# A change to a kernel

A Trainium2 kernel in raw Bass. Each change is traced through the code before it is run; then its result is given, and at the end why.

## The inputs

From the reference program:

~~~python
D_MODEL = 1024
BATCH = 1
SEQ = 256
DEPTH = 2
DEC_BATCH = 8
DEC_SEQ = 4
PAST_LEN = 2048
PAGE_SIZE = 128
N_MIXERS = 2
N_GLA_LAYERS = (DEPTH + 1) // 2
N_MLSTM_LAYERS = DEPTH // 2
N_DENSE_LAYERS = (DEPTH + 1) // 2
N_MOE_LAYERS = DEPTH // 2
QK_W = D_MODEL // 2
V_W = D_MODEL
GLA_HEADS = 4
GLA_DK = QK_W // GLA_HEADS
GLA_DV = V_W // GLA_HEADS
GLA_RANK = 16
GLA_TAU = 16.0
GLA_IN = 2 * QK_W + 2 * V_W + GLA_RANK
MLSTM_HEADS = 8
MLSTM_DK = QK_W // MLSTM_HEADS
MLSTM_DV = V_W // MLSTM_HEADS
GATE_CAP = 15.0
FORGET_BIAS = 3.0
MLSTM_IN = 2 * QK_W + 2 * V_W + 2 * MLSTM_HEADS
CHUNK = 64
D_FF = 2816
N_EXPERTS = 8
TOP_K = 2
D_FF_EXPERT = 3584
EPS = 1e-6
F32 = jnp.float32
kernel_name = 'gla_mlstm_hybrid_moe_decode_step'
~~~

The reference program's inputs, by name, type and shape:

~~~text
x_prompt: float32 [1, 256, 1024]
x_sample: float32 [8, 4, 1024]
state_gla_S: float32 [1, 8, 4, 128, 256]
state_mlstm_C: float32 [1, 8, 8, 64, 128]
state_mlstm_n: float32 [1, 8, 8, 64]
state_mlstm_m: float32 [1, 8, 8]
norm_mix: float32 [2, 1024]
norm_ffn: float32 [2, 1024]
norm_final: float32 [1024]
gla_w_in: float32 [1, 1024, 3088]
gla_w_a2: float32 [1, 16, 512]
gla_b_a: float32 [1, 512]
gla_g_norm: float32 [1, 4, 256]
gla_w_out: float32 [1, 1024, 1024]
mlstm_w_in: float32 [1, 1024, 3088]
mlstm_b_gate: float32 [1, 16]
mlstm_g_norm: float32 [1, 8, 128]
mlstm_w_out: float32 [1, 1024, 1024]
ffn_w_gu: float32 [1, 1024, 5632]
ffn_w_down: float32 [1, 2816, 1024]
moe_w_router: float32 [1, 1024, 8]
moe_b_router: float32 [1, 8]
moe_w_gu: float32 [1, 8, 1024, 7168]
moe_w_down: float32 [1, 8, 3584, 1024]
~~~

## The kernel

This version passes the check below. Parts that the changes do not touch are left out, as marked.

~~~python
from contextlib import ExitStack
import concourse.bass as bass
from concourse import mybir
F32 = mybir.dt.float32
F32R = mybir.dt.float32r
I32 = mybir.dt.int32
U32 = mybir.dt.uint32
ALU = mybir.AluOpType
ACT = mybir.ActivationFunctionType
AX_X = mybir.AxisListType.X
P = 128
D = 1024
KT = D // P
NP_, NB, NS = 256, 8, 4
NSM = NB * NS
T = NP_ + NSM
L = 128
NC = NP_ // L
TT = 3
TS = [(0, P), (P, P), (NP_, NSM)]
QK = 512
GH, GDV = 4, 256
MH, MDV = 8, 128
# ... lines 24 to 29 left out
CAP = 96
MORE = 5
ITEMS = NE + MORE + 1
SLOT = 2048
# ... lines 34 to 47 left out
WIDE = 512
STEPS = FE // WIDE
HALF = KT // 2
PER = 6 * STEPS
# ... lines 52 to 57 stand in the diff
        uses[name] = (bank, turns[bank])
        turns[bank] += 1
# ... lines 60 to 62 left out
    for layer in range(2):
# ... lines 64 to 109 left out
        else:
# ... lines 111 to 115 left out
            for hf in range(2):
# ... lines 117 to 123 stand in the diff
            use(l + f"up{c}b", 7)
# ... lines 125 to 127 left out
        use(l + "o2", 4)
# ... lines 129 to 150 stand in the diff
                base = 0 if (f % 2 == 0) else 4
# ... lines 152 to 171 left out
def trunk_kernel(nc, ins, outs):
    uses, static_turns = bank_plan()
    (y_p, y_s, S_p, C_p, n_p, m_p, S_s, C_s, n_s, m_s) = outs
    h_rows = nc.dram_tensor("h_rows", [ROWS, D], F32, kind="Internal").ap()
    x_rows = nc.dram_tensor("x_rows", [ROWS, D], F32, kind="Internal").ap()
    with ExitStack() as ctx:
        def sb(name, shape, dt=F32):
            return ctx.enter_context(nc.sbuf_tensor(name, shape, dt))
        def sem(name):
            return ctx.enter_context(nc.semaphore(name))
# ... lines 182 to 189 left out
        psum = [ctx.enter_context(nc.psum_tensor(f"bank{b}", [P, 512], F32)) for b in range(8)]
        ident = sb("ident", [P, P])
        ones = sb("ones", [P, P])
        before = sb("before", [P, P])
        causal = sb("causal", [P, P])
        causal_s = sb("causal_s", [NSM, NSM])
        batch_of = sb("batch_of", [3 * NSM, NB])
# ... lines 197 to 219 left out
        eb = sb("eb", [P, 4, NC + NB])
# ... lines 221 to 224 left out
        m_chunk = sb("m_chunk", [MH, 3, NC + NB])
# ... lines 226 to 229 left out
        n_turned = par_rows[0:4 * (NB + 1), :]
# ... lines 231 to 253 left out
        with nc.sbuf_tensor("work", [P, WORK], F32) as work_mem:
            work = work_mem
        with nc.sbuf_tensor("work_split", [P, WORK], F32R) as work_split_mem:
            work_split = work_split_mem
        def area(at, *dims, rows_=P, of=None):
            n = 1
            for d in dims:
                n *= d
            v = (work if of is None else of)[0:rows_, at:at + n]
            if len(dims) == 2:
                v = v.rearrange("p (a b) -> p a b", a=dims[0])
            if len(dims) == 3:
                v = v.rearrange("p (a b c) -> p a b c", a=dims[0], b=dims[1])
            return v
# ... lines 268 to 271 left out
        kend = area(3456, 4, T)
        t1 = area(4608, 4, T)
        t2 = area(5760, 4, T)
        o0 = area(4608, 8, T)
        sq0 = area(2304, 8, T)
        gate_r = area(6912, 8, T)
# ... lines 278 to 296 stand in the diff
        S0 = area(16000, 2, GH, GDV)
# ... lines 298 to 305 left out
        num = area(0, MH, T)
        sq1 = area(4608, MH, T)
        mh_hi = area(12288, KT, T, of=work_split)
        mh_lo = area(14592, KT, T, of=work_split)
        mw_hi = [area(at, SLOT, of=work_split) for at in (16896, 18944, 20992)]
        mw_hi1 = [area(at, SLOT, of=work_split) for at in (8960, 16896, 18944, 20992, 16896, 18944, 20992, 16896)]
        cand_v = area(24112, 2 * TT + 1, 2, NE)
# ... lines 313 to 322 stand in the diff
        ffg = area(6336, 2, T)
# ... lines 324 to 326 left out
        def es(name, shape, dt=F32):
            return expert_mem.enter_context(nc.sbuf_tensor(name, shape, dt))
# ... lines 329 to 334 left out
        for n, a in enumerate((aT_hi, aT_lo)):
            at = 3 * WIDE + n * 4 * CAP
# ... lines 337 to 359 left out
        p_zero = sem("p_zero")
# ... lines 361 to 381 left out
        osq_added = sem("osq_added")
# ... lines 383 to 390 left out
        qg_ready = sem("qg_ready")
# ... lines 392 to 397 stand in the diff
        v3hi_ready = sem("v3hi_ready")
# ... lines 399 to 406 stand in the diff
# ... lines 407 to 427 left out
        norm_ready = sem("norm_ready")
        n_new_ready = sem("n_new_ready")
        prompt_S_stored = sem("prompt_S_stored")
# ... lines 431 to 435 left out
        g_loaded = sem("g_loaded")
# ... lines 437 to 470 left out
# ... lines 471 to 477 stand in the diff
            return ring[:, s * SLOT:(s + 1) * SLOT], s
# ... lines 479 to 483 left out
        def full(name):
            b, k = uses[name]
            return bank_full[b], k + 1
        def copied(name):
            b, k = uses[name]
            return bank_free[b], k + 1
# ... lines 490 to 644 left out
        def _(gp):
# ... lines 646 to 695 left out
# ... lines 696 to 723 stand in the diff
                    n = (KT - 1) * (i - 1) + kt
                    gp.tensor_tensor(hT[:, 0, :], hT[:, 0, :], hT[:, kt, :], ALU.add).then_inc(sq_added, 1)
# ... lines 726 to 731 stand in the diff
                for a in range(2):
                    gp.dma_start(Cs[b][64 * a:64 * a + 64], by_half(ins["state_mlstm_C"][0, b], a))\
                        .then_inc(S_loaded[b], 16)
            gp.wait_ge(*full("Fw7"))
# ... lines 736 to 738 left out
# ... lines 739 to 768 stand in the diff
# ... lines 769 to 828 left out
        def _(pe):
            taken = [0]
            def begin(name):
                b, k = uses[name]
                if k:
                    pe.wait_ge(bank_free[b], k)
                return psum[b]
            def end(mm, name):
                mm.then_inc(bank_full[uses[name][0]], 1)
# ... lines 838 to 856 left out
            def norm(i, name):
                bk = begin(name)
                for kt in range(KT):
                    pe.wait_ge(sq_ready, KT * i + kt + 1)
                    mm = pe.matmul(bk[:, 0:T], ones[:, :], hT[:, kt, :], start=(kt == 0), stop=(kt == KT - 1))
                end(mm, name)
                normed[0] = i // 2
# ... lines 864 to 993 left out
                qk_tile("L0", "q", m)
# ... lines 995 to 998 left out
            qk_tile("L0", "k", 0)
# ... lines 1000 to 1004 left out
                qk_tile("L0", "k", m)
# ... lines 1006 to 1021 left out
                    r_tile("L0", 0)
# ... lines 1023 to 1026 left out
            def norm_row(l, h):
                bk = begin(f"{l}nb{h}")
                end(pe.matmul(bk[:, 0:T], head_row[:, h, :], row_parts[:, :], start=True, stop=True), f"{l}nb{h}")
            def update(l, c):
                for half, x in enumerate("ab"):
                    name = f"{l}up{c}{x}"
                    bk = begin(name)
                    for h in range(2):
                        g = 2 * half + h
# ... lines 1036 to 1051 stand in the diff
                    bk = begin(name)
                    for m in range(per):
                        g = per * half + m
                        mm = pe.matmul(bk[:, m * n:(m + 1) * n], v_tok[0:n, tt, g * P:(g + 1) * P], scores(g),
# ... lines 1056 to 1061 stand in the diff
                for half, x in enumerate("ab"):
# ... lines 1063 to 1069 left out
                pe.wait_ge(*copied(f"L0kt{tt}"))
# ... lines 1071 to 1077 stand in the diff
            own_part(1, P, lambda g: P0[:, 1, g // 2, :], ["L0o1a", "L0o1b"])
# ... lines 1079 to 1117 stand in the diff
            for c in range(FBLK):
# ... lines 1119 to 1148 left out
            qk_tile("L1", "q", 0)
            norm_of_sum(2, "L1ss")
            for m in range(1, 4):
                qk_tile("L1", "q", m)
# ... lines 1153 to 1160 left out
                qk_tile("L1", "k", m)
# ... lines 1162 to 1225 left out
            r_tile("L1", 0)
# ... lines 1227 to 1238 left out
            r_tile("L1", 1)
# ... lines 1240 to 1255 left out
            r_tile("L1", 2)
# ... lines 1257 to 1267 left out
            r_tile("L1", 3)
            def own_samples():
                pe.wait_ge(*copied("L1sc2"))
                own_part(2, NSM, lambda g: P1s[:, g, :], ["L1o2"])
                den_own(2, NP_, NSM, P1s)
                pe.wait_ge(norm_ready, NC + 1)
                for g in range(MH):
                    mm = pe.matmul(den[0:MH, NP_:T], head_col[:, g, :], qn[:, g, :], start=False, stop=True, skip_group_check=True)
                end(mm, "L1den")
# ... lines 1277 to 1282 stand in the diff
            inter = begin("L1in0")
# ... lines 1284 to 1315 stand in the diff
                    token_tile(kt)
# ... lines 1317 to 1322 left out
            for s in range(TT):
                n = TT - s
                mm = pe.matmul(bk[:, (s + 1) * NE:(TT + 1) * NE].rearrange("p (a e) -> p a e", a=n), ones[:, :],
                               chosen[:, s, :].unsqueeze(1).broadcast_to([P, n, NE]), start=False, stop=(s == TT - 1),
                               skip_group_check=True)
# ... lines 1328 to 1442 left out
        def _(ac):
# ... lines 1444 to 1448 left out
            def take(name):
                b, k = uses[name]
                ac.wait_ge(bank_full[b], k + 1)
                return psum[b]
            def free(ins_, name):
                ins_.then_inc(bank_free[uses[name][0]], 1)
# ... lines 1455 to 1460 left out
            def norm(i, name, source, readers, dst, late=1, between=(), inside={}):
# ... lines 1462 to 1478 left out
            def first_bits(g, n):
                raw, hi, _ = split_parts(g, n)
                i = PART_AT[g] + n
# ... lines 1482 to 1487 stand in the diff
                i = GATE_AT[l] + n
                ac.wait_ge(slot_loaded[i % EARLY_RING], 16 * (i // EARLY_RING + 1))
                if n >= 2:
                    ac.wait_ge(*full(f"L{l}r{2 * n - 3}"))
                ac.activation(hi, raw, ACT.Copy).then_inc(gatehi_ready, 1)
            def normed_hi(l, kts):
                for kt in kts:
                    ac.wait_ge(h_ready, KT * l + kt + 1)
                    ac.activation(th_hi[kt], hT[:, kt, :], ACT.Copy).then_inc(thi_ready, 1)
            def out_bits(l, n):
# ... lines 1498 to 1507 stand in the diff
            def gated_hi(l, o, tiles_):
                for g in tiles_:
                    ac.wait_ge(*copied(f"L{l}nb{g if l else g // 2}"))
                    ac.activation(o_hi[l][:, g, :], o[:, g, :], ACT.Copy).then_inc(ohi_ready, 1)
# ... lines 1512 to 1514 left out
            def values(l, after):
                for s in range(D // COLS):
# ... lines 1517 to 1521 left out
                    ac.activation(v_tok[0:NSM, 2, cols], bk[0:NSM, 0:COLS], ACT.Copy)
                    ac.activation(v3[:, cols], bk[0:STACK, 0:COLS], ACT.Copy).then_inc(v3hi_ready, 1)
# ... lines 1524 to 1534 stand in the diff
                if tt < 2:
                    for half, x in enumerate("ab"):
# ... lines 1537 to 1582 left out
            ac.activation(t1[:, :, :], cum[:, :, :], ACT.Exp, bias=zero, scale=-1 / TAU).then_inc(dec_ready, 1)
            first_bits(0, 6)
            def prepare_gates(l, s):
                if s < 2:
                    normed_hi(l, range(4 * s, 4 * s + 4))
                if s in (1, 2):
                    gate_bits(l, s - 1)
            values("L0", lambda s: prepare_gates(0, s))
# ... lines 1591 to 1632 stand in the diff
                if f % 2:
                    first_bits(1, f + 2)
# ... lines 1635 to 1665 left out
            ac.activation(k3_1[:, :], kz[0:STACK, NC, :], ACT.Copy).then_inc(k3hi_ready, 1)
# ... lines 1667 to 1670 left out
# ... lines 1671 to 1700 stand in the diff
            out_bits(1, 1)
# ... lines 1702 to 1793 left out
        def _(ve):
# ... lines 1795 to 1799 left out
            def take(name):
                b, k = uses[name]
                ve.wait_ge(bank_full[b], k + 1)
                return psum[b]
            def free(ins_, name):
                ins_.then_inc(bank_free[uses[name][0]], 1)
# ... lines 1806 to 1808 left out
            def stt(out, a, s, b, op0, op1):
                return ve.scalar_tensor_tensor(out=out, in0=a, scalar=s, in1=b, op0=op0, op1=op1)
# ... lines 1811 to 1822 left out
            def norm(i, name):
                free(ve.tensor_scalar(rbc[:, 0, :], take(name)[:, 0:T], 1.0 / D, EPS, ALU.mult, ALU.add), name)
                ve.wait_ge(inv_ready, i + 1)
                polish(rbc[:, 0, :], rbc[:, 1, :], rbc[:, 0, :],
                       lambda ins_: ins_.then_inc(rbc_ready, 1))
                ve.wait_ge(rbc_ready, i + 1)
# ... lines 1829 to 1858 left out
            def gate_lo(l, n):
                raw, hi, lo = gate_parts(l, n)
                ve.wait_ge(gatehi_ready, 4 * l + n + 1)
                ve.tensor_tensor(lo, raw, hi.bitcast(F32), ALU.subtract).then_inc(gatelo_ready, 1)
# ... lines 1863 to 1867 left out
            def out_lo(l, n):
                raw, hi, lo = out_parts(l, n)
                ve.wait_ge(outhi_ready, D // COLS * l + n + 1)
                ve.tensor_tensor(lo, raw, hi.bitcast(F32), ALU.subtract).then_inc(outlo_ready, 1)
# ... lines 1872 to 1951 left out
            value_tile("L0", 0)
            value_tile("L0", 1)
# ... lines 1954 to 1960 left out
            value_tile("L0", 2)
            ve.wait_ge(dec_ready, 5)
            ve.tensor_tensor(k0[:, :, :], k0[:, :, :], t1[:, :, :], ALU.mult).then_inc(qg_ready, 1)
            value_tile("L0", 3)
            values_lo("L0", 0, 0)
            mixer_lo(0, N_QKV - 1)
            value_tile("L0", 4)
            normed_lo(0, range(0, 4))
            values_lo("L0", 0, 1)
            value_tile("L0", 5)
            normed_lo(0, range(4, KT))
            gate_lo(0, 0)
            value_tile("L0", 6)
            values_lo("L0", 0, 2)
            value_tile("L0", 7)
# ... lines 1976 to 1986 left out
                    free(ve.tensor_tensor(P0s, bk, over_heads(causal_s[:, :], GH), ALU.mult), "L0sc2")
# ... lines 1988 to 1991 left out
            for c in range(NC):
# ... lines 1993 to 2003 left out
                if c == 0:
                    ve.wait_ge(*full("L0sc2"))
# ... lines 2006 to 2025 stand in the diff
            step(ve.tensor_tensor(rows[:, 2, :], rows[:, 2, :], rows[:, 1, :], ALU.mult))
            stt(row_parts[0:MH, :], rows[:, 2, :], 1.5, rows[:, 1, :], ALU.add, ALU.mult)
            step(stt(rows[:, 0, :], rows[:, 2, :], 1.5, rows[:, 1, :], ALU.add, ALU.mult))
# ... lines 2029 to 2034 stand in the diff
# ... lines 2035 to 2039 left out
            for m in range(KT):
# ... lines 2041 to 2052 stand in the diff
                for f in (f0, f0 + 1):
# ... lines 2054 to 2109 left out
            def both(out, x, y, op):
                for t0, t1_, c0, n in ((0, NP_, 0, NC), (NP_, T, NC, NB)):
                    w = (t1_ - t0) // n
                    ins_ = ve.tensor_tensor(rows[:, out, t0:t1_].rearrange("p (c t) -> p c t", c=n),
# ... lines 2114 to 2139 left out
                value_tile("L1", m)
            values_lo("L1", D // COLS, 0)
            mixer_lo(2, N_QKV - 1)
            value_tile("L1", 3)
            value_tile("L1", 4)
            normed_lo(1, range(0, 4))
            values_lo("L1", D // COLS, 1)
            value_tile("L1", 5)
# ... lines 2148 to 2163 left out
                    value_tile("L1", 6)
                    gate_lo(1, 0)
            values_lo("L1", D // COLS, 2)
            value_tile("L1", 7)
# ... lines 2168 to 2228 left out
            def add_memory(C, bk, half):
                v = bk[:, :].rearrange("p (j a v) -> p j a v", j=2, a=2)
                for a in range(2):
                    r = slice(64 * a, 64 * a + 64)
                    o = C[r, 2 * half:2 * half + 2, :]
                    ins_ = ve.tensor_tensor(o, o, v[r, :, a, :], ALU.add)
                return ins_
            for c in range(NC):
# ... lines 2237 to 2247 left out
                ve.tensor_tensor(n_cols[:, (c + 1) % 2].rearrange("p (j a) m -> p j a m", a=2),
                                 head_col[:, :, :].rearrange("p (j a) m -> p j a m", a=2),
                                 n_st[(c + 1) % 2].unsqueeze(2).unsqueeze(3).broadcast_to([P, 4, 2, MH]), ALU.mult)\
# ... lines 2251 to 2269 stand in the diff
                    ve.memset(slot_gate[:, :], 0.0).then_inc(pad_zero, 1)
                    step(ve.memset(lg[:, :, :], 0.0))
                    step(ve.memset(chosen[:, :, :], 0.0))
# ... lines 2273 to 2285 stand in the diff
                cols = slice(kt * P, (kt + 1) * P)
                ve.tensor_tensor(h_tok[:, 0:2, cols], x_acc[:, 0:2, cols], g_ffn[:, cols].unsqueeze(1).broadcast_to([P, 2, P]), ALU.mult)
                ve.tensor_tensor(h_tok[0:NSM, 2, cols], x_acc[0:NSM, 2, cols], g_ffn[0:NSM, cols], ALU.mult).then_inc(hg_ready, 1)
# ... lines 2289 to 2291 left out
            ve.wait_ge(g_loaded, 16)
# ... lines 2293 to 2454 left out
    arrays, ins, outs = {}, {}, []
# ... lines 2456 to 2458 left out
        ins[name] = nc.dram_tensor(f"in_{name}_dram", a.shape, _mybir.dt.from_np(a.dtype), kind="ExternalInput").ap()
# ... lines 2460 to 2464 left out
~~~

## The check

Each version is built for the chip and then run in the instruction-level simulator with its race detector on. The run must end, and the outputs must be finite and agree with the reference within bounds. A version can fail by a data race, a semaphore race, a deadlock, NaN or inf, wrong values, a read of memory that it has not written, or a refusal by the build. The simulator fills memory that was never written with NaN and refuses most reads of bytes that still belong to an earlier tile. The race detector takes semaphore waits and drains, with what follows from them, as order. Queue order serves between TensorE's matmuls and transposes, except in the row-tile case below; on another engine it does not order a compute instruction's write after an earlier compute instruction's read, whatever the distance. It also counts as data races, when nothing orders them, two engines on one PSUM bank and 32-partition quadrant, reads included; two matmuls from different row tiles of one tiling mode into one bank and quadrant; and two Pool instructions in which different Q7 cores both read or both write the same 16 partitions, the cores being counted from each operand's start partition. A wait on an engine's compute instruction covers its earlier compute instructions. Most reads of SBUF or PSUM bytes last written under another tensor's name are refused, padding included.

## Change 1, to the kernel above

~~~diff
--- before.py
+++ after.py
@@ -52,6 +52,8 @@
 WORK = 24576
 STACK = 3 * NSM
 BIG = 1024.0
+S_TURN = (6, 7, 0, 1, 2, 5, 3, 4)
+S_FIRST = 6
 def bank_plan():
     uses, turns = {}, [0] * 8
     def use(name, bank):
@@ -117,7 +119,7 @@
                 use(f"L1sc1{hf}", 3 + hf)
             use("L1db2", 5)
             use("L1sc2", 3)
-        for m in range(4):
+        for m in range(2 if layer == 0 else 4):
             pj(f"r{m}")
         for c in range(NC):
             use(l + f"up{c}a", 6)
@@ -129,22 +131,37 @@
         if layer == 1:
             use("L1den", 3)
             use("L1nt", 5)
-        use(l + "in0", 0)
         if layer == 0:
-            use(l + "in1", 1)
-        for b in range(NB):
-            pair = (6, 7) if b % 2 == 0 else (2, 3) if layer == 0 else (1, 2)
-            use(l + f"us{b}a", pair[0])
-            use(l + f"us{b}b", pair[1])
-        use(l + "r4", 0)
-        use(l + "ns", 5)
-        use(l + "r5", 1)
-        for h in range(GH if layer == 0 else MH):
-            use(l + f"nb{h}", (2, 0, 1)[h % 3])
-        use(l + "r6", 6)
-        use(l + "r7", 7)
-        for m in range(8):
-            use(l + f"w{m}", 3 + m % 5)
+            use("L0r2", 1)
+            use("L0in0", 0)
+            for p in range(NB):
+                for x, bank in zip("ab", ((6, 7), (2, 3))[p % 2]):
+                    use(f"L0us{p}{x}", bank)
+            use("L0r3", 1)
+            use("L0r4", 0)
+            use("L0ns", 5)
+            use("L0r5", 1)
+            use("L0r6", 4)
+            for h, bank in enumerate((0, 1, 0, 4)):
+                if h == 2:
+                    use("L0r7", 5)
+                use(f"L0nb{h}", bank)
+            for m, bank in enumerate((1, 5, 0, 4, 2, 3, 6, 7)):
+                use(f"L0w{m}", bank)
+        else:
+            use("L1in0", 0)
+            for p in range(NB):
+                use(f"L1us{p}", (6, 7, 1, 2)[p % 4])
+            use("L1r4", 0)
+            use("L1r5", 3)
+            use("L1ns", 5)
+            use("L1r6", 6)
+            for h in range(MH):
+                if h == 3:
+                    use("L1r7", 7)
+                use(f"L1nb{h}", (0, 5, 3)[h % 3])
+            for m in range(8):
+                use(f"L1w{m}", 3 + m % 5)
         if layer == 0:
             use("Fss", 3)
             for f in range(FFT):
@@ -278,19 +295,21 @@
         v_tok = area(9216, TT, D)
         kz = area(12288, NC + 1, QK)
         v3 = area(23552, D, rows_=STACK, of=work_split)
-        kb = area(9216, 2, QK, rows_=STACK, of=work_split)
+        v3_all = area(23552, D, of=work_split)
+        kb = area(9216, 2, QK, of=work_split)
+        kb1 = area(9216, 2, 2 * QK, of=work_split)
         k3_0 = area(3456, QK, rows_=STACK, of=work_split)
         qm0_mem = area(1152, NB * (GH * NSM + NS))
         qm0 = qm0_mem[:, 0:NB * GH * NSM].rearrange("p (b h t) -> p b h t", b=NB, h=GH)
         vT = [area(6912 + (NP_ + STACK) * n, NP_ + STACK) for n in range(4)]
         kx = area(8448, 4, STACK)
         rowx = area(8832, 2, STACK, rows_=MH)
-        o_tok0 = area(2304, D, rows_=NSM)
+        o_tok0 = area(2304, GDV)
         Ss = [area(at, GH, GDV) for at in (18048, 19072, 20096, 21120, 22144, 13824, 14848, 17024)]
         k3_1 = area(22528, QK, rows_=STACK, of=work_split)
         qm1_mem = area(4608, NB * (MH * NSM + NS))
         qm1 = qm1_mem[:, 0:NB * MH * NSM].rearrange("p (b g t) -> p b g t", b=NB, g=MH)
-        o_tok1 = area(10240, 4 * MDV, rows_=2 * NSM)
+        o_tok1 = area(12288, 2 * MDV)
         Cs = [area(18176 + 512 * b, 4, MDV) for b in range(NB)]
         P0 = area(14848, 2, GH, P)
         P0s = area(14848 + 1024, GH, NSM, rows_=NSM)
@@ -313,10 +332,10 @@
         picked = area(23552, 2 * TT + 1, MORE, 2 * NE)
         squares = area(6912, TT, D)
         g_ffn = area(23552, D)
-        out_hi = [[area(at, SLOT, of=work_split) for at in spots] for spots in ((10240, 20992, 18944, 16896), (14592, 12544, 10496, 20736))]
+        out_hi = [[area(at, SLOT, of=work_split) for at in spots] for spots in ((10240, 16896, 18944, 6912), (14592, 12544, 10496, 20736))]
         o_hi = [area(at, KT, T, of=work_split) for at in (0, 2304)]
         o_lo = [area(at, KT, T, of=work_split) for at in (2304, 4608)]
-        fw_hi = [area(at, SLOT, of=work_split) for at in (6912, 8960, 16896)]
+        fw_hi = [area(at, SLOT, of=work_split) for at in (8960, 16896, 6912)]
         ffa_hi = area(0, FFT, T, of=work_split)
         ffa_lo = [area(11296 + T * f if f < 3 else 18944 + T * (f - 3), T, of=work_split) for f in range(FFT)]
         h_hi, h_lo = mh_hi, mh_lo
@@ -392,6 +411,7 @@
         kend_ready = sem("kend_ready")
         S_loaded = [sem(f"S_loaded{b}") for b in range(NB)]
         S_stored = sem("S_stored")
+        S_last = sem("S_last")
         kb_ready = sem("kb_ready")
         kx_ready = sem("kx_ready")
         rowx_stacked = sem("rowx_stacked")
@@ -399,8 +419,7 @@
         k3hi_ready = sem("k3hi_ready")
         k3_ready = sem("k3_ready")
         qm_ready = sem("qm_ready")
-        inter_read = sem("inter_read")
-        C_scaled = sem("C_scaled")
+        own_done = sem("own_done")
         osq_ready = sem("osq_ready")
         mean_ready = sem("mean_ready")
         rowx_ready = sem("rowx_ready")
@@ -471,7 +490,7 @@
         N_CONST = 42
         N_FIRST = 5
         N_SMALL = 16 * 20
-        S_DONE = 16 * NB
+        S_DONE = 16 * S_FIRST
         C_DONE = S_DONE + 32 * NB
         def slot(i):
             s = i % EARLY_RING
@@ -696,28 +715,44 @@
             def load_S(b):
                 gp.dma_start(Ss[b], ins["state_gla_S"][0, b].rearrange("h k v -> k h v")).then_inc(S_loaded[b], 16)
             gp.wait_ge(*full("L0vt7"))
+            gp.memset(v3_all[STACK:P, :].bitcast(F32), 0.0).then_inc(p_zero, 1)
+            gp.wait_ge(p_zero, 1)
             gp.memset(P0[L // 2:P, :, :, 0:L // 2], 0.0).then_inc(p_zero, 1)
             for b in range(6):
                 load_S(b)
             gp.wait_ge(*full("L0o1b"))
             load_S(6)
+            gp.wait_ge(p_zero, 2)
+            gp.memset(kb[STACK:P, :, :].bitcast(F32), 0.0).then_inc(p_zero, 1)
+            gp.wait_ge(p_zero, 3)
             gp.wait_ge(*copied(f"L0up{NC - 1}a"))
             gp.wait_ge(*copied(f"L0up{NC - 1}b"))
             load_S(7)
             gp.dma_start(S_p[0, 0].rearrange("h k v -> k h v"), S0[:, 0]).then_inc(prompt_S_stored, 16)
-            for b in range(NB):
-                gp.wait_ge(*copied(f"L0us{b}a"))
-                gp.wait_ge(*copied(f"L0us{b}b"))
-                gp.dma_start(S_s[0, b].rearrange("h k v -> k h v"), Ss[b]).then_inc(S_stored, 16)
-            for h in range(GH):
-                gp.wait_ge(osq_ready, h + 1)
-                gp.tensor_tensor(sq0[:, 2 * h, :], sq0[:, 2 * h, :], sq0[:, 2 * h + 1, :], ALU.add).then_inc(osq_added, 1)
+            def store_S(p):
+                gp.wait_ge(*copied(f"L0us{p}a"))
+                gp.wait_ge(*copied(f"L0us{p}b"))
+                gp.dma_start(S_s[0, S_TURN[p]].rearrange("h k v -> k h v"), Ss[S_TURN[p]])\
+                    .then_inc(S_stored if p < S_FIRST else S_last, 16)
             def gate_outputs(l, o, tiles_):
                 for g in tiles_:
                     gp.wait_ge(*copied(f"L{l}r{g}"))
                     gp.wait_ge(osq_ready, (GH + g if l else g // 2) + 1)
                     gp.tensor_tensor(gate_r[:, g, :], gate_r[:, g, :], o[:, g, :], ALU.mult).then_inc(og_ready, 1)
-            gate_outputs(0, o0, range(KT))
+            store_S(0)
+            store_S(1)
+            for h in range(GH):
+                gp.wait_ge(osq_ready, h + 1)
+                gp.tensor_tensor(sq0[:, 2 * h, :], sq0[:, 2 * h, :], sq0[:, 2 * h + 1, :], ALU.add).then_inc(osq_added, 1)
+            gate_outputs(0, o0, range(3))
+            store_S(2)
+            store_S(3)
+            gate_outputs(0, o0, (3,))
+            store_S(4)
+            store_S(5)
+            gate_outputs(0, o0, range(4, KT))
+            store_S(6)
+            store_S(7)
             def add_squares(i):
                 for kt in range(1, KT):
                     gp.wait_ge(sq_ready, KT * i + kt + 1)
@@ -726,6 +761,7 @@
                     gp.wait_ge(sq_added, n)
             add_squares(1)
             gp.wait_ge(S_stored, S_DONE)
+            gp.wait_ge(S_last, 16 * (NB - S_FIRST))
             gp.wait_ge(prompt_S_stored, 16)
             add_squares(2)
             def load_C(b):
@@ -739,30 +775,39 @@
             for rows_out, done in ((h_rows, rows_zero), (x_rows, scattered)):
                 gp.dma_start(rows_out[T:ROWS, :], area(2304, D, rows_=CAP)).then_inc(done, 16)
             gp.wait_ge(*full("L1vt7"))
+            gp.memset(v3_all[STACK:P, :].bitcast(F32), 0.0).then_inc(p_zero, 1)
+            gp.wait_ge(p_zero, 4)
             for b in range(NB):
                 load_C(b)
+            gp.wait_ge(*full(f"L1up{NC - 1}b"))
+            gp.memset(kb1.bitcast(F32), 0.0).then_inc(p_zero, 1)
             gp.wait_ge(*copied(f"L1up{NC - 1}a"))
             gp.wait_ge(*copied(f"L1up{NC - 1}b"))
             for a in range(2):
                 gp.dma_start(by_half(C_p[0, 0], a), C1[64 * a:64 * a + 64, 0]).then_inc(prompt_C_stored, 16)
-            for b in range(NB):
-                gp.wait_ge(*copied(f"L1us{b}a"))
-                gp.wait_ge(*copied(f"L1us{b}b"))
+            def store_C(b):
+                gp.wait_ge(*copied(f"L1us{b}"))
                 for a in range(2):
                     gp.dma_start(by_half(C_s[0, b], a), Cs[b][64 * a:64 * a + 64]).then_inc(S_stored, 16)
-            gp.dma_start(g_ffn, ins["norm_ffn"][1:2, :].broadcast_to([P, D])).then_inc(g_loaded, 16)
             gp.wait_ge(*copied("L1nt"))
             gp.dma_start(n_s[0].rearrange("b (j a) k -> (b j) (a k)", a=2), n_turned[0:4 * NB, :]).then_inc(small_stored, 16)
             gp.dma_start(n_p[0, 0].rearrange("(j a) k -> j (a k)", a=2), n_turned[4 * NB:4 * (NB + 1), :]).then_inc(small_stored, 16)
             gp.dma_start(m_s[0].rearrange("b h -> h b"), m_chunk[:, 1, NC:NC + NB], allow_slow_non_contiguous=True).then_inc(small_stored, 16)
             gp.dma_start(m_p[0, 0].rearrange("(h a) -> h a", a=1), m_chunk[:, 1, NC - 1:NC], allow_slow_non_contiguous=True).then_inc(small_stored, 16)
-            gate_outputs(1, num, range(6))
+            for b in range(4):
+                store_C(b)
+            gate_outputs(1, num, range(4))
+            for b in range(4, NB - 1):
+                store_C(b)
+            gate_outputs(1, num, (4,))
+            store_C(NB - 1)
+            gp.dma_start(g_ffn, ins["norm_ffn"][1:2, :].broadcast_to([P, D])).then_inc(g_loaded, 16)
+            gate_outputs(1, num, range(5, KT))
             gp.wait_ge(small_stored, 16 * 4)
             gp.wait_ge(prompt_C_stored, 32)
             gp.wait_ge(S_stored, C_DONE)
             gp.memset(x_acc[:, 2, :], 0.0).then_inc(tok_cleared, 1)
             gp.memset(h_tok[:, 2, :], 0.0).then_inc(tok_cleared, 1)
-            gate_outputs(1, num, (6, 7))
             gp.iota(gate_token[:, :, 1:2], [[P, TT], [0, 1]], -MANY, 1, **small).then_inc(tok_ready, 1)
             gp.iota(pad_row[:, :], [[0, 1]], T, 1, **small).then_inc(tok_ready, 1)
             gp.memset(turn_mark[:, :], 0.0).then_inc(marked, 1)
@@ -1036,16 +1081,23 @@
                         mm = pe.matmul(bk[:, h * 256:(h + 1) * 256], kz[:, c, g * P:(g + 1) * P],
                                        v_tok[:, c, g * 256:(g + 1) * 256], start=True, stop=True)
                     end(mm, name)
-            def update_sample(l, b, n_before):
-                pe.wait_ge(kb_ready, n_before + b + 1)
+            def update_sample0(p):
+                pe.wait_ge(kb_ready, p + 1)
                 for half, x in enumerate("ab"):
-                    name = f"{l}us{b}{x}"
+                    name = f"L0us{p}{x}"
                     bk = begin(name)
                     for h in range(2):
                         g = 2 * half + h
-                        mm = pe.matmul(bk[:, h * 256:(h + 1) * 256], kb[:, b % 2, g * P:(g + 1) * P],
-                                       v3[:, g * 256:(g + 1) * 256], start=True, stop=True)
+                        mm = pe.matmul(bk[:, h * 256:(h + 1) * 256], kb[:, p % 2, g * P:(g + 1) * P],
+                                       v3_all[:, g * 256:(g + 1) * 256], start=True, stop=True)
                     end(mm, name)
+            def update_sample1(p):
+                pe.wait_ge(kb_ready, NB + p + 1)
+                bk = begin(f"L1us{p}")
+                for g in range(MH):
+                    mm = pe.matmul(bk[:, g // 2 * MDV:(g // 2 + 1) * MDV], kb1[:, p % 2, g * P:(g + 1) * P],
+                                   v3_all[:, g * MDV:(g + 1) * MDV], start=(g == 0), stop=(g == MH - 1), skip_group_check=True)
+                end(mm, f"L1us{p}")
             def own_part(tt, n, scores, names, done=False):
                 per = 8 // len(names)
                 for half, name in enumerate(names):
@@ -1056,6 +1108,7 @@
                                        start=(m == 0), stop=done, skip_group_check=True)
                     if done:
                         end(mm, name)
+                return mm
             def state_part(l, c, state, query):
                 pe.wait_ge(*copied(f"{l}up{c - 1}a"))
                 pe.wait_ge(*copied(f"{l}up{c - 1}b"))
@@ -1071,7 +1124,7 @@
             values_ready("L0")
             update("L0", 0)
             r_tile("L0", 1)
-            pe.wait_ge(p_zero, 1)
+            pe.wait_ge(p_zero, 2)
             pe.wait_ge(*copied("L0sc0"))
             own_part(0, P, lambda g: P0[:, 0, g // 2, :], ["L0o0a", "L0o0b"], done=True)
             pe.wait_ge(*copied("L0sc1"))
@@ -1079,39 +1132,48 @@
             state_part("L0", 1, lambda g: S0[:, 1, g // 2, (g % 2) * P:(g % 2 + 1) * P], lambda g: q0[:, g // 2, L:2 * L])
             update("L0", 1)
             r_tile("L0", 2)
-            r_tile("L0", 3)
+            pe.wait_ge(*copied("L0sc2"))
+            own_part(2, NSM, lambda g: P0s[:, g // 2, :], ["L0o2"]).then_inc(own_done, 1)
             pe.wait_ge(qm_ready, 1)
             for s in range(D // COLS):
                 pe.wait_ge(*copied(f"L0v{s}2"))
-            inter = [begin(f"L0in{x}") for x in range(2)]
+            inter = begin("L0in0")
             for b in range(NB):
                 pe.wait_ge(S_loaded[b], 16)
                 for h in range(GH):
-                    mm = pe.matmul(inter[h // 2][0:NSM, (h % 2) * GDV:(h % 2 + 1) * GDV], qm0[:, b, h, :], Ss[b][:, h, :],
-                                   start=(b == 0 and h % 2 == 0), stop=(b == NB - 1), skip_group_check=True)
-                    if b == NB - 1 and h % 2:
-                        end(mm, f"L0in{h // 2}")
-                update_sample("L0", b, 0)
-                if b == 0:
-                    pe.wait_ge(*copied("L0sc2"))
-                    own_part(2, NSM, lambda g: P0s[:, g // 2, :], ["L0o2"])
-            for g in range(8):
-                pe.wait_ge(*copied(f"L0in{g // 4}"))
-                mm = pe.matmul(psum[uses["L0o2"][0]][:, g * NSM:(g + 1) * NSM], o_tok0[:, g * P:(g + 1) * P], ident[0:NSM, 0:NSM],
+                    mm = pe.matmul(inter[h * NSM:(h + 1) * NSM, 0:GDV], qm0[:, b, h, :], Ss[b][:, h, :],
+                                   start=(b == 0), stop=(b == NB - 1), skip_group_check=True)
+            end(mm, "L0in0")
+            pe.wait_ge(p_zero, 3)
+            update_sample0(0)
+            update_sample0(1)
+            r_tile("L0", 3)
+            pe.wait_ge(*copied("L0in0"))
+            by_half_head = psum[uses["L0o2"][0]][:, 0:8 * NSM].rearrange("p (h a t) -> p a h t", h=GH, a=2)
+            for a in range(2):
+                mm = pe.matmul(by_half_head[:, a], o_tok0[:, a * P:(a + 1) * P], ident[:, :],
                                start=False, stop=True, skip_group_check=True)
             end(mm, "L0o2")
+            update_sample0(2)
+            update_sample0(3)
             r_tile("L0", 4)
+            update_sample0(4)
+            update_sample0(5)
             bk = begin("L0ns")
             for h in range(GH):
                 pe.wait_ge(osq_added, h + 1)
                 mm = pe.matmul(bk[0:MH, 0:T], head_col[:, h, :], sq0[:, 2 * h, :], start=(h == 0), stop=(h == GH - 1))
             end(mm, "L0ns")
             r_tile("L0", 5)
+            update_sample0(6)
+            update_sample0(7)
+            r_tile("L0", 6)
             pe.wait_ge(f_ready, 1)
-            for h in range(GH):
-                norm_row("L0", h)
-                if h in (1, 2):
-                    r_tile("L0", 5 + h)
+            norm_row("L0", 0)
+            norm_row("L0", 1)
+            r_tile("L0", 7)
+            norm_row("L0", 2)
+            norm_row("L0", 3)
             out_proj(0)
             for m in out_tiles(0):
                 pass
@@ -1277,6 +1339,7 @@
                 pe.wait_ge(n_new_ready, 1)
                 bk = begin("L1nt")
                 end(pe.transpose(bk[0:4 * (NB + 1), 0:P], n_all[:, :, :].rearrange("p b j -> p (b j)"), ident[:, :]), "L1nt")
+            own_samples()
             pe.wait_ge(qm_ready, 2)
             for s in range(D // COLS):
                 pe.wait_ge(*copied(f"L1v{s}2"))
@@ -1284,32 +1347,35 @@
             for b in range(NB):
                 pe.wait_ge(S_loaded[b], 16 + 32)
                 for j in range(4):
-                    mm = pe.matmul(inter[0:2 * NSM, j * MDV:(j + 1) * MDV], qm1[:, b, 2 * j:2 * j + 2, :], Cs[b][:, j, :],
-                                   start=(b == 0 and j == 0), stop=(b == NB - 1), skip_group_check=True)
-                if b < NB - 1:
-                    mm.then_inc(inter_read, 1)
-                else:
-                    end(mm, "L1in0")
-                update_sample("L1", b, NB)
-                if b == 0:
-                    own_samples()
+                    r = j % 2 * 2 * NSM
+                    mm = pe.matmul(inter[r:r + 2 * NSM, j // 2 * MDV:(j // 2 + 1) * MDV], qm1[:, b, 2 * j:2 * j + 2, :], Cs[b][:, j, :],
+                                   start=(b == 0 and j < 2), stop=(b == NB - 1), skip_group_check=True)
+            end(mm, "L1in0")
+            pe.wait_ge(p_zero, 5)
+            update_sample1(0)
+            update_sample1(1)
+            r_tile("L1", 4)
             pe.wait_ge(*copied("L1in0"))
-            for j in range(4):
-                mm = pe.matmul(psum[uses["L1o2"][0]][:, 2 * j * NSM:2 * (j + 1) * NSM], o_tok1[:, j * P:(j + 1) * P],
-                               ident[0:2 * NSM, 0:2 * NSM], start=False, stop=True, skip_group_check=True)
+            for a in range(2):
+                mm = pe.matmul(psum[uses["L1o2"][0]][:, a * P:(a + 1) * P], o_tok1[:, a * P:(a + 1) * P],
+                               ident[:, :], start=False, stop=True, skip_group_check=True)
             end(mm, "L1o2")
-            r_tile("L1", 4)
+            for p in range(2, 6):
+                update_sample1(p)
+            r_tile("L1", 5)
             bk = begin("L1ns")
             for g in range(MH):
                 pe.wait_ge(osq_ready, GH + g + 1)
                 mm = pe.matmul(bk[0:MH, 0:T], head_col[:, g, :], sq1[:, g, :], start=(g == 0), stop=(g == 7))
             end(mm, "L1ns")
-            r_tile("L1", 5)
+            update_sample1(6)
+            update_sample1(7)
+            r_tile("L1", 6)
             pe.wait_ge(f_ready, 2)
             for h in range(MH):
                 norm_row("L1", h)
-                if h in (2, 5):
-                    r_tile("L1", 6 + h // 5)
+                if h == 2:
+                    r_tile("L1", 7)
             out_proj(1)
             for m in out_tiles(1):
                 for kt in token_after[m]:
@@ -1482,6 +1548,8 @@
                 ac.wait_ge(slot_loaded[i % EARLY_RING], 16 * (i // EARLY_RING + 1))
                 if n >= HI_SLOTS:
                     ac.wait_ge(*static_loads[i - HI_SLOTS][1])
+                elif g == 1:
+                    ac.wait_ge(*full(f"L0w{(1, 3, 7)[n]}"))
                 ac.activation(hi, raw, ACT.Copy).then_inc(fhi_ready, 1)
             def gate_bits(l, n):
                 raw, hi, _ = gate_parts(l, n)
@@ -1498,10 +1566,15 @@
                 raw, hi, _ = out_parts(l, n)
                 i = OUT_AT[l] + n
                 ac.wait_ge(slot_loaded[i % EARLY_RING], 16 * (i // EARLY_RING + 1))
+                if l == 0 and n == 0:
+                    ac.wait_ge(own_done, 1)
                 if l == 0 and n == 1:
                     ac.wait_ge(S_stored, S_DONE)
+                    ac.wait_ge(prompt_S_stored, 16)
                 if l == 0 and n == 3:
-                    ac.wait_ge(prompt_S_stored, 16)
+                    ac.wait_ge(*copied(f"L0nb{GH - 1}"))
+                if l == 1 and n == 0:
+                    ac.wait_ge(*full("L1den"))
                 if l == 1 and n == 3:
                     ac.wait_ge(S_stored, C_DONE)
                 ac.activation(hi, raw, ACT.Copy).then_inc(outhi_ready, 1)
@@ -1524,11 +1597,19 @@
                     if s == 0:
                         first_bits(2 * int(l[1]), 7)
                     after(s)
-            def sample_keys(l, b, n_before):
+            def sample_keys0(p):
+                b = S_TURN[p]
+                if p >= 2:
+                    ac.wait_ge(*full(f"L0us{p - 2}b"))
+                ac.activation(kb[0:STACK, p % 2, :], k3_0[:, :].bitcast(F32), ACT.Copy, scale=batch_of[:, b:b + 1]).then_inc(kb_ready, 1)
+            def sample_keys1(b):
                 if b >= 2:
-                    ac.wait_ge(*full(f"{l}us{b - 2}b"))
-                ac.activation(kb[:, b % 2, :], (k3_0 if l == "L0" else k3_1)[:, :].bitcast(F32), ACT.Copy,
-                              scale=batch_of[:, b:b + 1]).then_inc(kb_ready, 1)
+                    ac.wait_ge(*full(f"L1us{b - 2}"))
+                for a in range(2):
+                    out = kb1[0:STACK, b % 2, :].rearrange("p (j c k) -> p j c k", j=4, c=4)[:, :, 3 * a, :]
+                    ins_ = ac.activation(out, k3_1[:, :].bitcast(F32).rearrange("p (j c k) -> p j c k", j=4, c=2)[:, :, a, :], ACT.Copy,
+                                         scale=batch_of[:, b:b + 1])
+                ins_.then_inc(kb_ready, 1)
             def gate(l, m, func):
                 free(ac.activation(gate_r[:, m, :], take(f"{l}r{m}")[:, 0:T], func, bias=zero), f"{l}r{m}")
             def output(l, o, tt):
@@ -1591,42 +1672,43 @@
             ac.activation(k3_0[:, :], take("L0kt2")[0:STACK, :], ACT.Copy).then_inc(k3hi_ready, 1)
             gate("L0", 0, ACT.Silu)
             gate("L0", 1, ACT.Silu)
-            gate_bits(0, 2)
             ac.wait_ge(qg_ready, 2)
             output("L0", o0, 0)
+            gate_bits(0, 2)
             output("L0", o0, 1)
             ac.wait_ge(*full("L0up0b"))
             ac.wait_ge(*copied("L0kt2"))
-            sample_keys("L0", 0, 0)
-            sample_keys("L0", 1, 0)
+            sample_keys0(0)
+            sample_keys0(1)
             gate("L0", 2, ACT.Silu)
+            out_bits(0, 0)
+            free(ac.activation(o_tok0[:, :], take("L0in0")[:, 0:GDV], ACT.Copy), "L0in0")
+            sample_keys0(2)
+            sample_keys0(3)
             gate("L0", 3, ACT.Silu)
-            gate_bits(0, 3)
-            for b in range(2, NB):
-                sample_keys("L0", b, 0)
-                if b == NB - 4:
-                    out_bits(0, 0)
-            for x in range(2):
-                free(ac.activation(o_tok0[:, x * 512:(x + 1) * 512], take(f"L0in{x}")[0:NSM, :], ACT.Copy), f"L0in{x}")
             output("L0", o0, 2)
             ac.wait_ge(*copied("L0o2"))
             ac.wait_ge(*copied("L0o1b"))
             ac.wait_ge(*full("L0sc2"))
             for h in range(GH):
                 ac.activation(sq0[:, 2 * h:2 * h + 2, :], o0[:, 2 * h:2 * h + 2, :], ACT.Square, bias=zero).then_inc(osq_ready, 1)
+            sample_keys0(4)
+            sample_keys0(5)
+            gate_bits(0, 3)
             gate("L0", 4, ACT.Silu)
+            sample_keys0(6)
+            sample_keys0(7)
+            gate("L0", 5, ACT.Silu)
             head_norm(1)
-            gate("L0", 5, ACT.Silu)
-            gated_hi(0, o0, (0, 1))
             gate("L0", 6, ACT.Silu)
-            gated_hi(0, o0, (2, 3))
+            gated_hi(0, o0, (0, 1, 2, 3))
             gate("L0", 7, ACT.Silu)
             out_bits(0, 1)
             gated_hi(0, o0, (4, 5, 6, 7))
             out_bits(0, 2)
             out_bits(0, 3)
             first_bits(1, 0)
-            norm(1, "Fss", "L0w", "L0r7", h_hi, between=(2,), inside={1: lambda: first_bits(1, 1)})
+            norm(1, "Fss", "L0w", "L0r7", h_hi, between=(2,), inside={3: lambda: first_bits(1, 1)})
             for f in range(FFT):
                 ac.wait_ge(*copied(f"Fg{f}"))
                 ac.activation(ffg[:, f % 2, :], ffg[:, f % 2, :], ACT.Silu, bias=zero).then_inc(fsilu_ready, 1)
@@ -1671,30 +1753,29 @@
             gate("L1", 2, ACT.Sigmoid)
             output("L1", num, 0)
             output("L1", num, 1)
-            ac.wait_ge(*full("L1up0b"))
+            ac.wait_ge(p_zero, 5)
             ac.wait_ge(k3_ready, 1)
-            sample_keys("L1", 0, NB)
-            sample_keys("L1", 1, NB)
+            sample_keys1(0)
+            sample_keys1(1)
             gate("L1", 3, ACT.Sigmoid)
+            out_bits(1, 0)
             gate_bits(1, 3)
-            for b in range(NB):
-                ac.wait_ge(*((inter_read, b + 1) if b < NB - 1 else full("L1in0")))
-                for j in range(4):
-                    ins_ = ac.activation(Cs[b][:, j, :], Cs[b][:, j, :], ACT.Copy, scale=eb[:, j, NC + b:NC + b + 1])
-                ins_.then_inc(C_scaled, 1)
-                if b + 2 < NB:
-                    sample_keys("L1", b + 2, NB)
-            free(ac.activation(o_tok1[:, :], take("L1in0")[0:2 * NSM, :], ACT.Copy), "L1in0")
+            free(ac.activation(o_tok1[:, :], take("L1in0")[:, 0:2 * MDV], ACT.Copy), "L1in0")
+            sample_keys1(2)
+            sample_keys1(3)
+            gate("L1", 4, ACT.Sigmoid)
             output("L1", num, 2)
+            sample_keys1(4)
+            sample_keys1(5)
             ac.wait_ge(*copied("L1o2"))
             ac.wait_ge(*copied("L1o1b"))
             ac.wait_ge(qw_ready, 8)
             for h in range(MH):
                 ac.activation(sq1[:, h, :], num[:, h, :], ACT.Square, bias=zero).then_inc(osq_ready, 1)
-            gate("L1", 4, ACT.Sigmoid)
-            out_bits(1, 0)
+            sample_keys1(6)
+            sample_keys1(7)
+            gate("L1", 5, ACT.Sigmoid)
             head_norm(2)
-            gate("L1", 5, ACT.Sigmoid)
             gated_hi(1, num, (0, 1))
             gate("L1", 6, ACT.Sigmoid)
             gated_hi(1, num, (2,))
@@ -2006,20 +2087,23 @@
                     step(ve.memset(qm0_mem, 0.0))
                     out = qm0_mem.rearrange("p (b x) -> p b x", b=NB)[:, :, 0:GH * NSM].rearrange("p b (h t) -> p b h t", h=GH)[:, :, :, 0:NS]
                     ve.tensor_copy(out, q0[:, :, NP_:T].rearrange("p h (b i) -> p b h i", b=NB)).then_inc(qm_ready, 1)
-            gate_lo(0, 2)
-            gate_lo(0, 3)
-            for b in range(NB):
+                    gate_lo(0, 2)
+            out_lo(0, 0)
+            def keep_state(p):
+                b = S_TURN[p]
                 ve.wait_ge(S_loaded[b], 16)
                 for half, x in enumerate("ab"):
-                    name = f"L0us{b}{x}"
+                    name = f"L0us{p}{x}"
                     bk = take(name)
                     for a in range(2):
                         h = 2 * half + a
                         ins_ = stt(Ss[b][:, h, :], Ss[b][:, h, :], eb[:, h, NC + b:NC + b + 1], bk[:, a * 256:(a + 1) * 256],
                                    ALU.mult, ALU.add)
                     free(ins_, name)
-            out_lo(0, 0)
+            for p in range(S_FIRST):
+                keep_state(p)
             ve.tensor_scalar(rows[:, 0, :], take("L0ns")[0:MH, 0:T], 1.0 / GDV, EPS, ALU.mult, ALU.add).then_inc(mean_ready, 1)
+            gate_lo(0, 3)
             ve.wait_ge(mean_ready, 1)
             ve.wait_ge(rowx_ready, 1)
             step(stt(rows[:, 2, :], rows[:, 0, :], -0.5, rows[:, 1, :], ALU.mult, ALU.mult))
@@ -2029,6 +2113,8 @@
             row_lo(row_parts, rows[:, 0, :], f_ready)
             ve.tensor_copy(m_chunk[:, 2, 0:1], rows[:, 2, 0:1]).then_inc(bank_free[uses["L0ns"][0]], 1)
             gated("L0", o0, GH, 2, 36)
+            for p in range(S_FIRST, NB):
+                keep_state(p)
             def last_bits(n):
                 raw, hi, lo = split_parts(1, n)
                 ve.wait_ge(fhi_ready, PART_BEFORE[1] + n + 1)
@@ -2041,12 +2127,13 @@
                 residual("L0w", (m,))
                 if m:
                     input_lo(1, h_hi, h_lo, m - 1)
-                if m == 2:
+                if m == 4:
                     last_bits(1)
             input_lo(1, h_hi, h_lo, KT - 1)
             last_bits(2)
             norm(1, "Fss")
             ve.wait_ge(prompt_S_stored, 16)
+            ve.wait_ge(S_last, 16 * (NB - S_FIRST))
             for f0 in range(0, FFT, 2):
                 for f in (f0, f0 + 1):
                     free(ve.tensor_tensor(ffg[:, f % 2, :], take(f"Fg{f}")[:, 0:T], rbc[:, 1, :], ALU.mult), f"Fg{f}")
@@ -2251,19 +2338,25 @@
                     .then_inc(norm_ready, 1)
                 if c == 0:
                     sample_queries()
+            ve.tensor_copy(m_chunk[:, 2, 0:1], m_chunk[:, 1, 0:1]).then_inc(norm_ready, 1)
             gate_lo(1, 2)
-            ve.tensor_copy(m_chunk[:, 2, 0:1], m_chunk[:, 1, 0:1]).then_inc(norm_ready, 1)
+            free(ve.tensor_copy(n_turned[:, :], take("L1nt")[0:4 * (NB + 1), 0:P]), "L1nt")
+            out_lo(1, 0)
             gate_lo(1, 3)
-            for b in range(NB):
-                ve.wait_ge(C_scaled, b + 1)
-                for half, x in enumerate("ab"):
-                    free(add_memory(Cs[b], take(f"L1us{b}{x}"), half), f"L1us{b}{x}")
-                if b == 1:
-                    free(ve.tensor_copy(n_turned[:, :], take("L1nt")[0:4 * (NB + 1), 0:P]), "L1nt")
+            def keep_memory(b):
+                ve.wait_ge(S_loaded[b], 16 + 32)
+                bk = take(f"L1us{b}")
+                for j in range(4):
+                    ins_ = stt(Cs[b][:, j, :], Cs[b][:, j, :], eb[:, j, NC + b:NC + b + 1], bk[:, j * MDV:(j + 1) * MDV], ALU.mult, ALU.add)
+                free(ins_, f"L1us{b}")
+            keep_memory(0)
+            keep_memory(1)
             free_step(ve.tensor_copy(rows[:, 8, :], take("L1den")[0:MH, 0:T]), "L1den")
             step(stt(rows[:, 9, :], rows[:, 8, :], -1.0, rows[:, 8, :], ALU.mult, ALU.max))
             step(ve.tensor_tensor(rows[:, 9, :], rows[:, 9, :], rows[:, 6, :], ALU.max))
             step(ve.reciprocal(rows[:, 9, :], rows[:, 9, :]))
+            for b in range(2, 6):
+                keep_memory(b)
             def clear_rows(h):
                 if h == 5:
                     ve.memset(selT[:, :].bitcast(F32), 0.0).then_inc(pad_zero, 1)
@@ -2273,13 +2366,14 @@
             free_step(ve.tensor_tensor(rows[:, 0, :], take("L1ns")[0:MH, 0:T], rows[:, 9, :], ALU.mult), "L1ns")
             step(ve.tensor_tensor(rows[:, 0, :], rows[:, 0, :], rows[:, 9, :], ALU.mult))
             ve.tensor_scalar(rows[:, 0, :], rows[:, 0, :], 1.0 / MDV, EPS, ALU.mult, ALU.add).then_inc(mean_ready, 1)
+            keep_memory(6)
             ve.wait_ge(mean_ready, 2)
             ve.wait_ge(rowx_ready, 2)
             polish(rows[:, 0, :], rows[:, 1, :], rows[:, 2, :], step)
             ve.tensor_tensor(row_parts[0:MH, :], rows[:, 1, :], rows[:, 9, :], ALU.mult)
             step(ve.tensor_tensor(rows[:, 0, :], rows[:, 1, :], rows[:, 9, :], ALU.mult))
             row_lo(row_parts, rows[:, 0, :], f_ready)
-            out_lo(1, 0)
+            keep_memory(7)
             gated("L1", num, MH, 1, 44, clear_rows)
             def token_gain(kt):
                 ve.wait_ge(*copied(f"Mx{kt}"))
~~~

### Trace

1. The diff in order.
 - Constants `S_TURN`, `S_FIRST` are new.
 - The bank plan of both layers is rewritten: L0 `in1` goes, L1 `us{p}` becomes one bank, and r, nb and w banks move.
 - Areas: `v3_all`, `kb` (128 rows), new `kb1`, `o_tok0` (2304, 256 wide), `o_tok1` (12288, 256 wide), `out_hi[0]`, `fw_hi`.
 - Semaphores: `S_last` and `own_done` are added, `inter_read` and `C_scaled` removed; `S_DONE` becomes 96.
 - Pool: zero memsets of spare rows on `p_zero`, split state stores, interleaved `gate_outputs`.
 - PE: `update_sample0/1`, the inter product spread over quadrants, new tile order.
 - ACT: new waits in `first_bits` and `out_bits`, new `sample_keys0/1`, new order around the squares.
 - VectorE: `keep_state`, `keep_memory`, reordered `gate_lo` and `out_lo`.

2. L0 bank plan against PE order.
 - Bank 0: in0, r4, nb0, nb2, w2 in both.
 - Bank 1: r2, r3, r5, nb1, w0 in both.
 - Bank 4: o2, r6, nb3, w3. Bank 5: ns, r7, w1.
 - Banks 6/7 and 2/3 alternate for us0 to us7.
 - L1: bank 0 in0, r4, nb0, nb3, nb6; bank 3 den, r5, nb2, nb5; bank 5 nt, ns, nb1, nb4, nb7; bank 6 us0, us4, r6; bank 7 us1, us5, r7. PE issues them in that order, so the turn counts agree.

3. Does L0 deadlock? `update_sample0(2)` needs kb_ready 3, from ACT after full us0b, and banks 6/7 from `keep_state(0)`. VectorE first passes `out_lo(0, 0)`, fed by ACT's `out_bits(0, 0)`, whose `own_done` PE raises before the inter product. ns needs `osq_added`, which Pool produces after `store_S(0)` and `store_S(1)`. ACT's gate 7 waits through `gated_hi` on nb1, which needs only tiles 0 to 3 of `gate_outputs`. r7's bank 5 is released by the copy before `gated`. `keep_state(6)` and (7) come after `gated` and before the w residuals that need those banks. No cycle appears in the printed lines.

4. The L0 inter product. `inter[h * NSM:(h + 1) * NSM, 0:GDV]` writes rows 0-31, 32-63, 64-95, 96-127. With `start=(b == 0)` each clears only its own quadrant; the Trainium skill's PSUM page gives the zero region as bank × written quadrants. All 128 rows of columns 0 to 255 are written, so `o_tok0` is full. The two identity matmuls put half a of head h at tile 2h + a through `by_half_head`, which matches g. This closes.

5. p_zero counts. L0: v3_all 1, P0 2, kb 3. L1: v3_all 4, kb1 5. Each memset is preceded by a wait on the previous count, and PE waits 2, 3 and 5. Rows 96 to 127 of `kb` and `v3_all` are therefore zero, written under `work_split`, before the 128-row matmuls. `kb1`'s unused columns are covered by its whole-area memset, and ACT waits for 5 before writing keys.

6. Does `out_hi[0]` cover live bytes? Spot 10240..12288 is v_tok tiles 1 and 2; `own_done` covers their PE readers. Spot 16896..18944 holds Ss[7], part of Ss[0] and S0; both store waits stand before it. Spot 18944..20992 holds parts of Ss[0], Ss[1] and Ss[2], all among the first six of `S_TURN`. Spot 6912..8960 is gate_r, guarded by copied nb3. `fw_hi` 8960, 16896 and 6912 wait for w1, w3 and w7, the last readers of the matching out slots. These close.

7. Who else holds the bytes that the moved `sample_keys0` reads? It reads `k3_0[:, :].bitcast(F32)`, with `k3_0 = area(3456, QK, rows_=STACK, of=work_split)`: columns 3456 to 3967, rows 0 to 95. The squares go to `sq0 = area(2304, 8, T)`, where T = 288, so tile n starts at 2304 + 288n. Tile 4 is 3456..3743 and tile 5 is 3744..4031. The two tiles cover all of `k3_0`.

8. ACT's order, run by hand. Before the change all eight key calls came ahead of the squares. Now `sample_keys0(0)` to `(3)` precede them; then `for h in range(GH): ac.activation(sq0[:, 2 * h:2 * h + 2, :], ...)` runs; then `sample_keys0(4)`, `(5)`, and later `(6)`, `(7)`. At h = 2 tiles 4 and 5 are written under the name `work`. For p = 4, b = S_TURN[4] = 2, the wait is full us2b, and the operand is `k3_0` under `work_split`.

9. Could a line refill or move `k3_0`? ACT's write to it is `ac.activation(k3_0[:, :], take("L0kt2")...)`, once, before gate 0, and the wait on copied `L0kt2` stands before `sample_keys0(0)`. No printed line rewrites it between the squares and p = 4. The `sq0` declaration is unchanged, and `work` and `work_split` occupy the same addresses, as the first context closes before the second opens. The check refuses most reads of bytes last written under another tensor's name. This holds on every schedule, since ACT is a strict FIFO and the squares come first.

10. A companion fault: Pool's `gp.tensor_tensor(sq0[:, 2 * h, :], ...)` at h = 2 writes 3456..3743 after osq_ready 3, and nothing orders it against ACT's read for p = 4. That is also a data race, though which access comes first depends on timing. Were both let through, states 2, 5, 3 and 4 would be updated with squares in place of keys.

11. The same question in L1: `k3_1` is 22528..23039, `sq1` is 4608..6911, and Cs[7] ends at 22272. No overlap, so the L1 reorder stands.

12. Weighing: the bank plan, counts and layer 1 close. The fault is `k3_0` under `sq0`. The read at `sample_keys0(4)` finds bytes last written as `work`, whatever the schedule, so a refused read is the likeliest first failure; the unordered Pool write is the rival.

Verdict before the run: it reads memory that it has not written, or goes out of bounds (chance of passing: 5 in 100).

### Result

The version failed with a data race.

~~~text
RaceCondition: Single-core race (core 0)
READ(work_split) without proper synchronization with prior op WRITE(work) which is Activation instruction #93, but this READ is only synchronized with Activation instructions through #90.
Prior Instruction I-6791 : ACT Activation out=[dt.float32@work_set+3456:[[24576, 128], [1, 576]]] in=[dt.float32@work_set+5760:[[24576, 128], [1, 576]], dt.float32@one_col_set+1:[[2, 128], [1, 1]], 1, 0] func=ActivationFunctionType.Square  update:S[osq_ready]++1
Current Instruction I-6794 : ACT Activation wait:S[bank_full7]>=12 out=[dt.float32r@work_split_set+9216:[[24576, 96], [1, 512]]] in=[dt.float32@work_split_set+3456:[[24576, 96], [1, 512]], 0, dt.float32@batch_of_set+2:[[8, 96], [1, 1]], 0] func=ActivationFunctionType.Copy  update:S[kb_ready]++1
~~~

## Trying a fix

Steps 7 to 9 found it: I-6791 is the h = 2 square, writing `work` from 3456 for 576 columns, and I-6794 is `sample_keys0(4)`, reading `work_split` from 3456 with `batch_of` column 2. Step 12 expected a refusal; the race is reported first. The last four key reads must precede that square, with a semaphore between.

~~~diff
--- before.py
+++ after.py
@@ -1692,11 +1692,11 @@
             ac.wait_ge(*full("L0sc2"))
             for h in range(GH):
+                if h == 2:
+                    for p in range(4, NB):
+                        sample_keys0(p)
+                    ac.wait_ge(kb_ready, NB)
                 ac.activation(sq0[:, 2 * h:2 * h + 2, :], o0[:, 2 * h:2 * h + 2, :], ACT.Square, bias=zero).then_inc(osq_ready, 1)
-            sample_keys0(4)
-            sample_keys0(5)
             gate_bits(0, 3)
             gate("L0", 4, ACT.Silu)
-            sample_keys0(6)
-            sample_keys0(7)
             gate("L0", 5, ACT.Silu)
             head_norm(1)
~~~

All eight key reads now complete before squares 4 and 5, and Pool's add at h = 2 follows through `osq_ready`. `kb_ready` reaches 8 without `L0ns`: keys 6 and 7 need only us4b and us5b, which PE issues after r4 and before it waits for `osq_added`, and VectorE frees their banks before `L0ns`. Squares 0 and 1 stop at 3456, so they may stay ahead. A second fault hidden in left-out areas or in the layer 1 rewrite is the main risk. Chance of passing: 66 in 100.

The patched version failed with a data race.

~~~text
RaceCondition: Single-core race (core 0)
WRITE(work_split) without proper synchronization with prior op READ(work_split) which is DVE instruction #350, but this WRITE is only synchronized with DVE instructions through #348.
Prior Instruction I-8395 : DVE TensorTensor wait:S[fhi_ready]>=41 out=[dt.float32r@ring_lo_set+2048:[[14336, 128], [1, 1536]]] in=[dt.float32@ring_set+2048:[[14336, 128], [1, 1536]], dt.float32@work_split_set+8960:[[24576, 128], [1, 1536]]] op=AluOpType.subtract  update:S[flo_ready]++1
Current Instruction I-7015 : ACT Activation wait:S[slot_loaded2]>=208 out=[dt.float32r@work_split_set+8960:[[24576, 128], [1, 2048]]] in=[dt.float32@ring_set+4096:[[14336, 128], [1, 2048]], 0, 1, 0] func=ActivationFunctionType.Copy  update:S[fhi_ready]++1
~~~

### A second try, on top of the first

The first fault is gone; another one, which it hid, now shows. DVE I-8395 reads the rounded half of a weight part at 8960, 1536 wide; ACT I-7015 then writes 8960 again from ring slot 2. That slot's raw part is likely the first of group 2, whose spot is `mw_hi1[0]` at 8960, and I-8395 likely serves the last part of group 1. The change turned `fw_hi` from (6912, 8960, 16896) to (8960, 16896, 6912). With three spots in turn, and 34 parts as the 1536 width suggests, the last part, n = 33, takes index 0. That was 6912, outside `mw_hi1`; it became 8960. For n below `HI_SLOTS`, `first_bits` has no wait in group 2. The old order cures this, with the waits turned likewise: 6912 after w7, 8960 after w1, 16896 after w3.

~~~diff
--- before.py
+++ after.py
@@ -336,5 +336,5 @@
         o_hi = [area(at, KT, T, of=work_split) for at in (0, 2304)]
         o_lo = [area(at, KT, T, of=work_split) for at in (2304, 4608)]
-        fw_hi = [area(at, SLOT, of=work_split) for at in (8960, 16896, 6912)]
+        fw_hi = [area(at, SLOT, of=work_split) for at in (6912, 8960, 16896)]
         ffa_hi = area(0, FFT, T, of=work_split)
         ffa_lo = [area(11296 + T * f if f < 3 else 18944 + T * (f - 3), T, of=work_split) for f in range(FFT)]
@@ -1550,5 +1550,5 @@
                     ac.wait_ge(*static_loads[i - HI_SLOTS][1])
                 elif g == 1:
-                    ac.wait_ge(*full(f"L0w{(1, 3, 7)[n]}"))
+                    ac.wait_ge(*full(f"L0w{(7, 1, 3)[n]}"))
                 ac.activation(hi, raw, ACT.Copy).then_inc(fhi_ready, 1)
             def gate_bits(l, n):
~~~

The end of group 1 regains the spots that passed before the change, so `mw_hi1[0]` no longer meets the last part. At its start each spot still waits for the last output tile that reads it. ACT now stops for w7 before the norm, but w0 to w7 use eight different banks, freed before the residual loop, so PE can reach w7. The untested layer 1 rewrite and left-out guards remain the risk. Chance of passing: 66 in 100.

The patched version passed the check.

The run confirms that both races are gone; the version was not run on a chip. The patch cures them, but no run tested the second hunk alone. It gives up the last four key calls behind the squares, and the new `fw_hi` order. "must precede that square" is too strong: disjoint areas would do. "has no wait" is false: `slot_loaded` is waited on. The second try guessed at left-out lines: group, part count and turn of spots.

## Why change 1 failed

Between compute instructions the check grants queue order only to TensorE's matmuls and transposes, the row-tile case apart, so an ACT compute read after an ACT compute write needs a semaphore wait or a drain. Before the change all eight key calls came first, and the reverse order was covered too: PE ended `L0o2` after the last `update_sample`, which waited on `kb_ready`, and ACT waited on copied `L0o2` before squaring.

The second fault falls under the same rule between engines: the wait on `slot_loaded` orders a new part after its load, not after the last read of the spot it is written to. The old `fw_hi` order kept the last part away from the next group's first spot.

A chip would likely be harmed by the first fault: the squares come first in ACT's strict FIFO and no printed line rewrites `k3_0`, so by the code its keys are overwritten before the calls for p = 4 to 7, and only a stale read could still see them (not run).

The trace in hindsight. Steps 7 to 9 found the right bytes and the right pair. The error is step 9's "ACT is a strict FIFO and the squares come first", taken as completion order, so the read was expected to be refused by name. The Trainium skill's VectorE page states that the flush between instructions does not make a same-engine read after write safe, and cites a ScalarE case.

The printed wait before the key call for p = 4 is `ac.wait_ge(*full(f"L0us{p - 2}b"))`, which depends on PE and on the keys for p = 2, issued before the squares. Nothing in it covers the square at h = 2, so the race was visible.

Step 10 looked for a race only on Pool's side. Pool's write into `sq0[:, 4, :]` against the same key read is likely real but was not run against the change as first made; in the patched version that write follows the key reads through `osq_ready`. Step 12 left out the race between two ACT instructions.

Step 6 checked `fw_hi` only where its spots are first filled. It did not ask which spot the last part holds when `mw_hi1[0]`, at 8960, is written. That was a second fault, which the first one hid.

To carry over. When a change moves a read of one buffer past a write to another that shares its columns, both on one queue other than TensorE's, look for a semaphore wait or a drain covering that write; without one, forecast a race before a refused read. When it reorders a rotation of spots, check the last use of each spot as well as the first.
